# A change to a kernel

A Trainium2 kernel in raw Bass. Each change is traced through the code before it is run; then its result is given, and at the end why.

## The inputs

From the reference program:

~~~python
D_MODEL = 1024
BATCH = 1
SEQ = 256
DEPTH = 1
D_MIX = D_MODEL
ATTN_WIDTH = D_MIX // 2
HGRN_WIDTH = D_MIX - ATTN_WIDTH
ATTN_HEAD_DIM = 64
N_Q_HEADS = ATTN_WIDTH // ATTN_HEAD_DIM
N_KV_HEADS = 2
KV_WIDTH = N_KV_HEADS * ATTN_HEAD_DIM
WINDOW = 128
ATTN_BLOCK = 128
HGRN_HEAD_DIM = 128
N_HGRN_HEADS = HGRN_WIDTH // HGRN_HEAD_DIM
HGRN_CHUNK = 64
N_EXPERTS = 32
TOP_K = 4
D_EXPERT = D_MODEL
SWIGLU_LIMIT = 7.0
SWIGLU_ALPHA = 1.702
LN_EPS = 1e-5
RMS_EPS = 1e-6
DEEPNORM_ALPHA = (2.0 * DEPTH) ** 0.25
DEEPNORM_BETA = (8.0 * DEPTH) ** -0.25
IN_WIDTHS = (ATTN_WIDTH, KV_WIDTH, KV_WIDTH, HGRN_WIDTH, HGRN_WIDTH, HGRN_WIDTH, HGRN_WIDTH, HGRN_WIDTH)
IN_COLS = sum(IN_WIDTHS)
IN_SPLITS = tuple(int(c) for c in np.cumsum(IN_WIDTHS)[:-1])
kernel_name = 'hymba_swa_hgrn2_moe_encoder'
_drawn_inputs = setup_inputs
def setup_inputs(seed: int = 0) -> dict:
    key = jax.random.key(seed)
    ks = jax.random.split(key, 20)
    f32 = jnp.float32
    nrm = lambda k, shape, sc: jax.random.normal(k, shape, f32) * sc
    col_scale = jnp.concatenate([
        jnp.full((w,), sc, f32) for w, sc in zip(
            IN_WIDTHS, (1.0, 1.0, DEEPNORM_BETA, 1.0, DEEPNORM_BETA, 1.0, 1.0, 1.0))])
    return {
        'x': nrm(ks[0], (BATCH, SEQ, D_MODEL), 1.0),
        'emb_ln_g': 1.0 + nrm(ks[1], (D_MODEL,), 0.02),
        'emb_ln_b': nrm(ks[2], (D_MODEL,), 0.02),
        'w_in': nrm(ks[3], (DEPTH, D_MODEL, IN_COLS), D_MODEL ** -0.5) * col_scale,
        'attn_sink': nrm(ks[4], (DEPTH, N_Q_HEADS), 0.5),
        'hgrn_lb_logits': nrm(ks[5], (2, DEPTH + 1, HGRN_WIDTH), 0.1),
        'hgrn_norm_g': 1.0 + nrm(ks[6], (DEPTH, HGRN_WIDTH), 0.02),
        'w_out': nrm(ks[7], (DEPTH, D_MIX, D_MODEL), D_MIX ** -0.5 * DEEPNORM_BETA),
        'ln1_g': 1.0 + nrm(ks[8], (DEPTH, D_MODEL), 0.02),
        'ln1_b': nrm(ks[9], (DEPTH, D_MODEL), 0.02),
        'w_router': nrm(ks[10], (DEPTH, D_MODEL, N_EXPERTS), D_MODEL ** -0.5),
        'b_router': nrm(ks[11], (DEPTH, N_EXPERTS), 0.01),
        'w_up': nrm(ks[12], (DEPTH, N_EXPERTS, D_MODEL, 2 * D_EXPERT), D_MODEL ** -0.5),
        'b_up': nrm(ks[13], (DEPTH, N_EXPERTS, 2 * D_EXPERT), 0.01),
        'w_down': nrm(ks[14], (DEPTH, N_EXPERTS, D_EXPERT, D_MODEL), D_EXPERT ** -0.5 * DEEPNORM_BETA),
        'b_down': nrm(ks[15], (DEPTH, N_EXPERTS, D_MODEL), 0.01),
        'ln2_g': 1.0 + nrm(ks[16], (DEPTH, D_MODEL), 0.02),
        'ln2_b': nrm(ks[17], (DEPTH, D_MODEL), 0.02),
    }
def setup_inputs(seed=0):
    import zlib
    import numpy as np
    out = dict(_drawn_inputs(seed))
    spreads = {}
    factors = {'attn_sink': 4.59,
     'hgrn_norm_g': 4.64,
     'b_router': 2.935,
     'b_up': 8.0,
     'b_down': 8.0,
     'ln2_g': 2.864,
     'ln2_b': 2.874}
    for name, (base, spread) in spreads.items():
        noise = np.random.default_rng([zlib.crc32(name.encode()), seed]).standard_normal(out[name].shape)
        drawn = base * np.exp(spread * noise) if base else spread * noise
        out[name] = __import__('jax').numpy.asarray(drawn.astype(out[name].dtype))
    for name, factor in factors.items():
        out[name] = (out[name] * factor).astype(out[name].dtype)
    return out
~~~

## The kernel

This version passes the check below. Parts that the changes do not touch are left out, as marked.

~~~python
from contextlib import ExitStack
import concourse.bass as bass
# ... lines 3 to 8 stand in the diff
ACT = mybir.ActivationFunctionType
AX_X = mybir.AxisListType.X
P = 128
TOPK = 4
WINDOW = 128
HG_CHUNK = 64
# ... lines 15 to 19 left out
SLOTS = 64
def counted(eng, sem):
    state = {"n": 0}
    def tick(ins):
        state["n"] += 1
        ins.then_inc(sem, 1)
    def settle():
        eng.wait_ge(sem, state["n"])
    def link(ins):
        tick(ins)
        settle()
    return link, tick, settle, state
def encoder_layer(nc, x, emb_ln_g, emb_ln_b, w_in, attn_sink, hgrn_lb_logits, hgrn_norm_g, w_out,
                  ln1_g, ln1_b, w_router, b_router, w_up, b_up, w_down, b_down, ln2_g, ln2_b, out):
    D = x.shape[2]
    KT = D // P
    TT = x.shape[1] // P
    TOK = TT * P
    NE = w_router.shape[2]
    FF = w_down.shape[2]
# ... lines 40 to 44 left out
    NC = TOK // HG_CHUNK
    NPASS = NE + TOK * TOPK // (SLOTS + 1) + 1
    NPASS += NPASS % 2
    UPC, DNC = KT, KT // 2
    CHUNKS = UPC + DNC
    CW = 2 * FF
# ... lines 51 to 54 left out
    UNITS = [(n, h) for n, _, w in GROUPS for h in range(w // 256)]
    UI = {u: i for i, u in enumerate(UNITS)}
    WBUF = 3
    with ExitStack() as ctx:
        def sb(name, shape, dt=F32):
            return ctx.enter_context(nc.sbuf_tensor(name, shape, dt))
        def sem(name):
            return ctx.enter_context(nc.semaphore(name))
        bank = [ctx.enter_context(nc.psum_tensor(f"bank{i}", [P, 512], F32)) for i in range(8)]
        with nc.sbuf_tensor("ring_r", [P, CHUNKS, CW], F32R) as ring_r, \
                nc.sbuf_tensor("wbuf_r", [P, WBUF, 4096], F32R) as wbuf_r, \
                nc.sbuf_tensor("hT_r", [P, KT, TOK], F32R) as hT_r:
            pass
        ring = sb("ring", [P, CHUNKS, CW])
        wbuf = sb("wbuf", [P, WBUF, 4096])
        hT = sb("hT", [P, KT, TOK])
# ... lines 71 to 76 left out
        score = [wide(0), wide(1)]
        probT = [wide(2), wide(3)]
        state = ring[:, 2, :].rearrange("p (d i n) -> p d i n", d=2, i=2)
        state3 = ring[:, 3, 0:1024].rearrange("p (d n) -> p d n", d=2)
# ... lines 81 to 90 stand in the diff
        route = hT[:, :, :].rearrange("p k n -> p (k n)")
        hot = route[:, 0:2 * TT * TOPK * NE].rearrange("p (m t j e) -> p m t j e", m=2, t=TT, j=TOPK)
        pick = route[:, 512:512 + TT * SLOTS].rearrange("p (t n) -> p t n", t=TT)
        gpick = route[:, 640:640 + TT * 2 * SLOTS].rearrange("p (t n) -> p t n", t=TT)
        keyp, gatep = (route[:, o:o + TT * NPASS].rearrange("p (t n) -> p t n", t=TT) for o in (1024, 1152))
        keyT = route[0:NE, 1280:1280 + TOK]
        dlt = route[0:NE, 1536:1536 + 3 * NPASS].rearrange("p (i n) -> p i n", i=3)
        h_high = ring_r[:, 2, :].rearrange("p (k n) -> p k n", k=KT)
# ... lines 99 to 101 left out
        def w_raw(u):
            return wbuf[:, u % WBUF, 0:2048]
        lnp = sb("lnp", [P, 2, D])
        kpad = lnp[:, 0, :].rearrange("p (g o n) -> p g o n", g=NG, o=2)
        catm = sb("cat", [P, TT * D])
        cat = catm[:, :].rearrange("p (t n) -> p t n", t=TT)
        mixa = sb("mixa", [P, 4 * NH * TOK])
# ... lines 109 to 112 left out
        side = [mixa[:, 0:CW], wbuf[:, 1, 0:CW], wbuf[:, 1, CW:2 * CW], mixa[:, CW:2 * CW], catm[:, :]]
        SIDE = CHUNKS - len(side)
        va = sb("va", [P, TT, P])
        ident = sb("ident", [P, P])
# ... lines 117 to 120 left out
        dist = sb("dist", [P, TT, TOK])
        iota_s = sb("iota_s", [P, 2, SLOTS])
# ... lines 123 to 126 left out
        wr = sb("wr", [P, KT, NE])
# ... lines 128 to 130 left out
        embT = sb("embT", [P, 2, KT])
# ... lines 132 to 152 left out
        gate = sb("gate", [P, TT, NE])
        key = sb("key", [P, TT, NE])
        cnt = sb("cnt", [NE, 8])
        esel = sb("esel", [P, NPASS])
# ... lines 157 to 166 stand in the diff
                 "kpT_ready aT_ready S_ready chunk_used picked put_ps gath_done xg_ready xT_ps actT_ps "
                 "scat_done scat_read put_ready xT_ready actT_ready y_ready glu_ready sig_ready act_ready "
                 "acc_ready stored dve_step act_step pool_step tail_step").split()
# ... lines 170 to 173 left out
        chunk_in = [sem(f"chunk_in{i}") for i in range(CHUNKS)]
# ... lines 175 to 193 left out
        def job_is_done(eng, j):
            eng.wait_ge(s["job_done"], J[j] + 1)
# ... lines 196 to 205 left out
        def unit_is_done(eng, name, half=1):
            eng.wait_ge(s["proj_done"], UI[name, half if (name, 1) in UI else 0] + 1)
# ... lines 208 to 216 left out
            return proj_bank(name, c)[:, :].rearrange("p (h n) -> p h n", h=2)
        def chunk_of(d, i):
            return i if d == 0 else NC - 1 - i
# ... lines 220 to 226 stand in the diff
        def load_chunk(sp, e, c, aside=False):
            dst = side[c - SIDE] if aside else ring[:, c, :]
# ... lines 229 to 237 stand in the diff
            for t in range(TT):
                sp.dma_start(X[:, t, :], x_v[:, t, :]).then_inc(s[f"x_in{t}"], 16)
            for u, (name, h) in enumerate(UNITS):
                if u >= WBUF:
                    sp.wait_ge(s["proj_done"], u - WBUF + 1)
# ... lines 243 to 246 left out
                sp.dma_start(w_raw(u).rearrange("p (k n) -> p k n", k=KT),
                             w_in_v[:, :, c0:c0 + 256]).then_inc(win_in[u % WBUF], 16)
            for i in range(2):
                sp.wait_ge(s["proj_done"], len(UNITS) - 2 + i)
                sp.dma_start(wbuf[:, 1 + i, :].rearrange("p (k n) -> p k n", k=4),
                             w_out_v[:, 4 * i:4 * i + 4, :]).then_inc(s["wout_in"], 16)
# ... lines 253 to 262 left out
            sp.wait_ge(s["job_done"], J["o", 1, 0] + 1)
# ... lines 264 to 266 left out
            sp.wait_ge(s["rec_cat"], TT)
            load_chunk(sp, 0, 3)
            load_chunk(sp, 0, SIDE + 3, aside=True)
# ... lines 270 to 277 stand in the diff
            sp.wait_ge(s["x1_ready"], 2 * TT)
            sp.dma_start(lnp[:, 0, :], ln2_g[0].partition_broadcast(P)).then_inc(s["ln2_in"], 16)
            sp.dma_start(lnp[:, 1, :], ln2_b[0].partition_broadcast(P)).then_inc(s["ln2_in"], 16)
            def replaces(p, c):
                sp.wait_ge(s["chunk_used"], p * CHUNKS + c + 1)
# ... lines 283 to 285 left out
            for c in range(SIDE, CHUNKS):
# ... lines 287 to 291 left out
            for c in range(SIDE, CHUNKS):
# ... lines 293 to 298 left out
            npass = sp.value_load(plan[0:1, NPASS:NPASS + 1], min_val=NE, max_val=NPASS - 1)
            with sp.Fori(4, npass) as p:
                e = sp.value_load(plan[0:1, bass.ds(p, 1)], min_val=0, max_val=NE - 1)
                for c in range(CHUNKS):
                    replaces(p - 1, c)
                    load_chunk(sp, e, c)
            for t in range(TT):
                for n in range(2):
                    w = slice(n * D // 2, (n + 1) * D // 2)
# ... lines 308 to 311 left out
        def _(pool):
            link, _, _, _ = counted(pool, s["pool_step"])
            const, _, _, _ = counted(pool, s["consts"])
# ... lines 315 to 317 left out
            link(g.memset(ident[:, :], 0.0))
            const(g.affine_select(out=ident[:, :], in_=ident[:, :], compare_op=ALU.not_equal, fill=1.0, base=0,
# ... lines 320 to 331 left out
            link(g.iota(dist[:, :, :], pattern=[[-P, TT], [1, TOK]], base=0, channel_multiplier=-1,
                        allow_small_or_imprecise_dtypes=True))
            link(g.affine_select(out=dist[:, :, :], in_=dist[:, :, :], compare_op=ALU.is_ge, fill=FAR,
                                 base=WINDOW, pattern=[[P, TT], [-1, TOK]], channel_multiplier=1))
            const(g.affine_select(out=dist[:, :, :], in_=dist[:, :, :], compare_op=ALU.is_ge, fill=-FAR,
                            base=WINDOW, pattern=[[-P, TT], [1, TOK]],
                            channel_multiplier=-1))
            const(g.iota(iota_s[:, :, :], pattern=[[0, 2], [1, SLOTS]], base=0, channel_multiplier=0,
# ... lines 340 to 342 left out
            const(g.memset(esel[:, :], 0.0))
            const(g.memset(putT[:, :], 0.0))
            low, _, _, _ = counted(pool, s["low_ready"])
            padded, _, _, _ = counted(pool, s["pad_ready"])
            for u in range(len(UNITS)):
                high_is_ready(pool, u)
                low(g.tensor_tensor(w_part(u, 0), w_raw(u), w_part(u, 1).bitcast(F32), ALU.subtract))
            for d in range(2):
                job_is_done(pool, ("kpT", d, TT - 1))
                for o in range(2):
                    padded(g.memset(kpt(d, o)[(1 - o) * HG_CHUNK:(2 - o) * HG_CHUNK, :, :], 0.0))
            zero, _, _, _ = counted(pool, s["zeroed"])
# ... lines 355 to 360 stand in the diff
            a = nc.scalar
            link, tick, settle, _ = counted(act, s["act_step"])
            act.dma_start(rows[0:16, :], hgrn_lb_logits.rearrange("d i (h p) -> (d i h) p", p=P)).then_inc(s["rows_in"], 16)
            act.dma_start(rows[16:24, :], emb_ln_g.rearrange("(k p) -> k p", p=P)).then_inc(s["rows_in"], 16)
            act.dma_start(rows[24:32, :], emb_ln_b.rearrange("(k p) -> k p", p=P)).then_inc(s["rows_in"], 16)
            def ln_std(n, t):
                act.wait_ge(s["var_ready"], 2 * n + t + 1)
                a.activation(rstd[:, t:t + 1], mv[:, t, 1:2], ACT.Sqrt, bias=epsc[:, 0:1]).then_inc(s["std_ready"], 1)
            def preload(f):
                link(a.activation(warm[:, :], epsc[:, 0:1], f))
            def turned(kind, t, i):
                job_is_done(act, (kind, t, i))
                read(a.copy(hT[:, 4 * i:4 * i + 4, t * P:(t + 1) * P],
                            job_bank((kind, t, i))[:, :].rearrange("p (k n) -> p k n", k=4)), (kind, t, i))
            act.wait_ge(s["consts"], EPS_CONSTS)
# ... lines 376 to 378 left out
            def high(u):
                act.wait_ge(win_in[u % WBUF], 16 * (u // WBUF + 1))
                a.copy(w_part(u, 1), w_raw(u)).then_inc(s["high_act"], 1)
            high(0)
            act.wait_ge(s["hT_params"], 1)
            for t in range(TT):
                job_is_done(act, ("hT", t, 0))
                for k in range(4):
                    ins = a.activation(hT[:, k, t * P:(t + 1) * P], job_bank(("hT", t, 0))[:, k * P:(k + 1) * P],
                                       ACT.Identity, bias=embT[:, 1, k:k + 1], scale=embT[:, 0, k:k + 1])
                    tick(ins)
                settle()
                read(a.copy(h_high[:, 0:4, t * P:(t + 1) * P], hT[:, 0:4, t * P:(t + 1) * P]), ("hT", t, 0))
# ... lines 392 to 404 left out
            def log_gate(d):
                act.wait_ge(s["logf_ready"], d + 1)
                a.activation(hg[d]["C"], hg[d]["qe"], ACT.Ln).then_inc(s["logf_in"], 1)
            def exps(d):
                act.wait_ge(s["exps_in"], 2 * d + 1)
                a.activation(hg[d]["qrel"], hg[d]["A"], ACT.Exp).then_inc(s["k_ready"], 1)
                a.activation(hg[d]["krel"], hg[d]["A"], ACT.Exp, scale=-1.0).then_inc(s["k_ready"], 1)
                act.wait_ge(s["exps_in"], 2 * d + 2)
                a.activation(hg[d]["kp"], hg[d]["Dl"], ACT.Exp).then_inc(s["k_ready"], 1)
                a.activation(hg[d]["qe"], hg[d]["C"], ACT.Exp).then_inc(s["k_ready"], 1)
            def probs(b):
                act.wait_ge(s["mx_ready"], b + 1)
                for j in range(QPG):
                    sc = score[b % 2][:, j * TOK:(j + 1) * TOK]
                    tick(a.activation(sc, sc, ACT.Exp, bias=nm[:, b % 2, j:j + 1], scale=DH ** -0.5,
# ... lines 420 to 445 left out
            a.copy(tiles_of(q4, 1), pair("qa", 1)).then_inc(proj_read[GI["qa"]], 1)
# ... lines 447 to 470 left out
            def cat_turned(i):
                job_is_done(act, ("catT", i, 0))
                read(a.copy(hT[:, 2 * i:2 * i + 2, :].rearrange("p k n -> p (k n)"), job_bank(("catT", i, 0))[:, :]),
# ... lines 474 to 477 left out
            for t in range(TT):
                job_is_done(act, ("o", t, 0))
                for h in range(NH):
                    w = slice(h * P, (h + 1) * P)
# ... lines 482 to 485 left out
                a.activation(rr[:, t, :], ssq[:, t, :], ACT.Sqrt, bias=epsc[:, 1:2], scale=1.0 / P).then_inc(s["rms_std"], 1)
                if t == 0:
                    job_is_done(act, ("catT", 2, 0))
                    read(a.copy(hT[:, 4:8, 0:P], job_bank(("catT", 2, 0))[:, :].rearrange("p (k n) -> p k n", k=4)),
# ... lines 490 to 497 left out
            for t in range(TT):
                a.activation(g4[:, t, :], m8[:, t, 0:TOPK], ACT.Exp, bias=nm0[:, t:t + 1],
                             accum_out=gs[:, t:t + 1]).then_inc(s["g4_ready"], 1)
            def tokens_in(p):
                act.wait_ge(s["gath_done"], p + 1)
                a.copy(xg, bank[0][:, :]).then_inc(s["xg_ready"], 1)
                act.wait_ge(s["xT_ps"], p + 1)
                a.copy(xT.rearrange("p (c i) s -> p i c s", c=2),
                       bank[1][:, :].rearrange("p (i c s) -> p i c s", i=4, c=2)).then_inc(s["xT_ready"], 1)
            def expert_pass(p, last=False):
                for n in range(2):
                    act.wait_ge(s["glu_ready"], 2 * p + n + 1)
                    w = slice(n * 256, n * 256 + 256)
                    a.activation(sig[:, w], glu[:, w], ACT.Sigmoid, scale=SIG_ALPHA).then_inc(s["sig_ready"], 1)
                if last:
                    preload(ACT.Sqrt)
                act.wait_ge(s["put_ps"], p + 2)
                a.copy(putT[:, :], bank[2][:, 0:TOK]).then_inc(s["put_ready"], 1)
                act.wait_ge(s["actT_ps"], p + 1)
                a.copy(actT, bank[3][:, :]).then_inc(s["actT_ready"], 1)
# ... lines 518 to 531 stand in the diff
                expert_pass(p)
            expert_pass(last_pass, last=True)
            for t in range(TT):
                ln_std(2, t)
        @block.vector
        def _(dve):
            v = nc.vector
            link, tick, settle, vstate = counted(dve, s["dve_step"])
            def norm_stats(src, t):
                for h in range(2):
                    tick(v.bn_stats(st[:, t, h, :], src[:, t, h * 512:(h + 1) * 512]))
# ... lines 543 to 548 left out
            for t in range(TT):
# ... lines 550 to 553 left out
                v.tensor_scalar(X[:, t, :], X[:, t, :], mv[:, t, 0:1], rstd[:, t:t + 1], ALU.subtract,
                                ALU.mult).then_inc(s["h_ready"], 1)
            dve.wait_ge(s["lb_ps"], 1)
# ... lines 557 to 559 left out
            for t in range(TT):
                job_is_done(dve, ("hT", t, 1))
                for k in range(4):
                    tick(v.tensor_scalar(hT[:, 4 + k, t * P:(t + 1) * P], job_bank(("hT", t, 1))[:, k * P:(k + 1) * P],
                                         embT[:, 0, 4 + k:5 + k], embT[:, 1, 4 + k:5 + k], ALU.mult, ALU.add))
                settle()
                tt = slice(t * P, (t + 1) * P)
                read(v.tensor_copy(h_high[:, 4:8, tt], hT[:, 4:8, tt]), ("hT", t, 1))
            for t in range(TT):
                tt = slice(t * P, (t + 1) * P)
                for i in range(2):
                    k4 = slice(4 * i, 4 * i + 4)
                    job_is_read(dve, ("hT", t, i))
                    v.tensor_tensor(h_low[:, k4, tt], hT[:, k4, tt], h_high[:, k4, tt].bitcast(F32),
                                    ALU.subtract).then_inc(s["h_split"], 1)
            link(v.tensor_tensor(lbs[:, :, :], lbt[:, :, 0, :], lbt[:, :, 1, :], ALU.max))
# ... lines 576 to 581 stand in the diff
            link(v.tensor_tensor(lbs[:, :, :], lbe[:, :, 0, :], lbe[:, :, 1, :], ALU.add))
            link(v.reciprocal(lbs[:, :, :], lbs[:, :, :]))
            link(v.tensor_tensor(lb[:, :, :], lbe[:, :, 0, :], lbs[:, :, :], ALU.mult))
            link(v.tensor_scalar(oml[:, :, :], lb[:, :, :], -1.0, 1.0, ALU.mult, ALU.add))
            job_is_done(dve, ("hT", 1, 1))
            dve.wait_ge(s["emb_in"], 32)
            for t in range(TT):
                link(v.tensor_tensor(X[:, t, :], X[:, t, :], lnp[:, 0, :], ALU.mult))
                link(v.tensor_tensor(X[:, t, :], X[:, t, :], lnp[:, 1, :], ALU.add))
            link(v.memset(kpad, 0.0))
            unit_is_done(dve, "kv")
            for g in range(NG):
                for o in range(2):
                    tick(v.tensor_copy(kpad[o * DH:(o + 1) * DH, g, o, :], proj_bank("kv", 0)[g * DH:(g + 1) * DH, 0:TOK]))
            tick(v.tensor_copy(va[:, :, :], proj_bank("kv", 1)[:, 0:TOK].rearrange("p (t n) -> p t n", t=TT)))
            settle()
            dve.sem_inc(proj_read[GI["kv"]], 1)
            def cseq(ap):
                return ap.rearrange("p (c n) -> p c n", n=HG_CHUNK)
            def gates(d):
                dve.wait_ge(proj_read[GI[f"zf{d}"]], 1)
                B = hg[d]
                for h in range(NH):
                    w = slice(h * TOK, (h + 1) * TOK)
                    tick(v.tensor_scalar(B["qe"][:, w], B["k"][:, w], oml[:, d, h:h + 1], lb[:, d, h:h + 1], ALU.mult, ALU.add))
                settle()
                v.tensor_scalar(B["k"], B["qe"], -1.0, 1.0, ALU.mult, ALU.add).then_inc(s["logf_ready"], 1)
            def rescaled(d):
                B = hg[d]
                dve.wait_ge(s["logf_in"], d + 1)
                way = slice(None, None, -1) if d else slice(None)
                link(v.tensor_tensor_scan(B["C"][:, way], scanm, B["C"][:, way], 0.0, ALU.mult, ALU.add))
                last, ref = (HG_CHUNK - 1, HG_CHUNK // 2) if d == 0 else (0, HG_CHUNK - 1 - HG_CHUNK // 2)
                C3 = cseq(B["C"])
                shape = [P, NH * NC, HG_CHUNK]
                v.tensor_tensor(cseq(B["A"]), C3, C3[:, :, ref:ref + 1].broadcast_to(shape),
                                ALU.subtract).then_inc(s["exps_in"], 1)
                v.tensor_tensor(cseq(B["Dl"]), C3[:, :, last:last + 1].broadcast_to(shape), C3,
                                ALU.subtract).then_inc(s["exps_in"], 1)
            def q_in():
# ... lines 622 to 626 left out
                dve.sem_inc(proj_read[GI["qh"]], 1)
            def scaled(d):
                B = hg[d]
                dve.wait_ge(s["k_ready"], 4 * d + 4)
                last = HG_CHUNK - 1 if d == 0 else 0
                tick(v.tensor_copy(decay[:, d, :], cseq(B["qe"])[:, :, last]))
# ... lines 633 to 662 left out
            def mixed(b):
# ... lines 664 to 673 left out
                dve.sem_inc(s["attn_cat"], 1)
                dve.sem_inc(job_read[J["pv", b, 0] % 4], 1)
# ... lines 676 to 727 left out
            dve.sem_inc(proj_read[GI["zg"]], 1)
# ... lines 729 to 731 left out
            for t in range(TT):
# ... lines 733 to 740 left out
                dve.sem_inc(s["rec_cat"], 1)
                dve.sem_inc(job_read[J["o", t, 0] % 4], 1)
# ... lines 743 to 745 left out
            def logits(t):
                dve.wait_ge(s["logit_done"], t + 1)
                link(v.tensor_tensor(lg[:, t, :], bank[4 + t][:, 0:NE], br[:, :], ALU.add))
# ... lines 749 to 752 left out
            for t in range(TT):
                for n in range(2):
                    dve.wait_ge(s["mix_done"], 2 * t + n + 1)
                    w = slice(n * 512, n * 512 + 512)
                    tick(v.scalar_tensor_tensor(out=X[:, t, w], in0=X[:, t, w], scalar=DEEP_ALPHA,
                                                in1=bank[4 + 2 * t + n][:, :], op0=ALU.mult, op1=ALU.add))
# ... lines 759 to 762 left out
                for n in range(2):
                    w = slice(n * 512, n * 512 + 512)
                    tick(v.scalar_tensor_tensor(out=X[:, t, w], in0=X[:, t, w], scalar=mv[:, t, 0:1],
                                                in1=lnp[:, 0, w], op0=ALU.subtract, op1=ALU.mult))
# ... lines 767 to 770 left out
                    v.scalar_tensor_tensor(out=X[:, t, w], in0=X[:, t, w], scalar=rstd[:, t:t + 1],
                                           in1=lnp[:, 1, w], op0=ALU.mult, op1=ALU.add).then_inc(s["x1_ready"], 1)
# ... lines 773 to 775 left out
            dve.sem_inc(s["top_ready"], 1)
            four = [P, TT, TOPK, NE]
            for t in range(TT):
                tick(v.tensor_tensor(hot[:, 0, t, :, :], iota_s[:, 0:1, 0:NE].broadcast_to([P, TOPK, NE]),
                                     i8f[:, t, 0:TOPK].unsqueeze(2).broadcast_to([P, TOPK, NE]), ALU.is_equal))
            settle()
            v.tensor_reduce(mask[:, :, :], hot[:, 0, :, :, :].rearrange("p t j e -> p t e j"), AX_X,
                            ALU.add).then_inc(s["mask_ready"], 1)
            dve.wait_ge(s["mask_ready"], 1)
            dve.wait_ge(s["rank_done"], 1)
            link(v.scalar_tensor_tensor(out=key[:, :, :], in0=bank[6][:, 0:TT * NE].rearrange("p (t e) -> p t e", t=TT),
                                        scalar=NOT_HERE, in1=mask[:, :, :], op0=ALU.add, op1=ALU.mult))
            v.tensor_scalar(key[:, :, :], key[:, :, :], -NOT_HERE, None, ALU.add).then_inc(s["key_ready"], 1)
# ... lines 789 to 795 stand in the diff
            for t in range(TT):
                tick(v.tensor_tensor(hot[:, 1, t, :, :], hot[:, 0, t, :, :],
                                     g4[:, t, :].unsqueeze(2).broadcast_to([P, TOPK, NE]), ALU.mult))
            settle()
            v.tensor_reduce(gate[:, :, :], hot[:, 1, :, :, :].rearrange("p t j e -> p t e j"), AX_X,
                            ALU.add).then_inc(s["gate_ready"], 1)
            link(v.tensor_copy(cnt[:, 0:1], bank[7][0:NE, 0:1]))
            for i in range(1, TOK // SLOTS):
                tick(v.tensor_scalar(cnt[:, i:i + 1], cnt[:, 0:1], float(SLOTS * i + 1), None, ALU.is_ge))
            settle()
# ... lines 806 to 812 stand in the diff
            link(v.scalar_tensor_tensor(out=dlt[:, 2, :], in0=dlt[:, 0, :], scalar=cnt[:, 4:5], in1=dlt[:, 1, :],
# ... lines 814 to 821 stand in the diff
                tick(v.tensor_scalar(acc[:, t, :], X[:, t, :], DEEP_ALPHA, None, ALU.mult))
            dve.wait_ge(s["plan_ps"], 1)
            v.tensor_copy(plan[0:1, 0:NPASS], bank[4][0:1, 0:NPASS]).then_inc(s["plan_ready"], 1)
            v.tensor_scalar(plan[0:1, NPASS:NPASS + 1], bank[4][0:1, NPASS:NPASS + 1], float(NE), None,
                            ALU.add).then_inc(s["plan_ready"], 1)
            v.tensor_scalar(plan[0:1, NPASS + 1:NPASS + 2], bank[4][0:1, NPASS:NPASS + 1], float(NE - 1), None,
                            ALU.add).then_inc(s["plan_ready"], 1)
            tick(v.tensor_copy(keyp[:, :, :], bank[6][:, 128:128 + TT * NPASS].rearrange("p (t n) -> p t n", t=TT)))
            tick(v.tensor_copy(gatep[:, :, :], bank[6][:, 256:256 + TT * NPASS].rearrange("p (t n) -> p t n", t=TT)))
            settle()
            dve.sem_inc(s["scat_read"], 1)
            done = vstate["n"]
            def scattered(p, q):
                dve.wait_ge(s["scat_done"], 4 * p + q + 1)
                w = slice((q % 2) * 512, (q % 2) * 512 + 512)
                v.tensor_tensor(acc[:, q // 2, w], acc[:, q // 2, w], bank[4 + q][:, :], ALU.add).then_inc(s["scat_read"], 1)
            def expert_pass(p, here, following, last=False):
                dve.wait_ge(s["put_ps"], p + 1)
                for t in range(TT):
                    v.tensor_scalar(gpick[:, t, :], iota_s[:, :, :].rearrange("p a n -> p (a n)"),
                                    keyp[:, t, here], gatep[:, t, here],
                                    ALU.is_equal, ALU.mult).then_inc(s["picked"], 1)
                dve.wait_ge(s["gath_done"], p + 1)
                dve.wait_ge(s["chunk_used"], p * CHUNKS + 2)
                for t in range(0 if last else TT):
                    v.tensor_scalar(pick[:, t, :], iota_s[:, 0, :], keyp[:, t, following], None,
                                    ALU.is_equal).then_inc(s["picked"], 1)
                if not last:
                    v.tensor_copy(bsel[:, :], esel[:, following].broadcast_to([P, SLOTS])).then_inc(s["picked"], 1)
                for n in range(2):
                    dve.wait_ge(s["chunk_used"], p * CHUNKS + UPC)
                    pair = bank[n][:, :].rearrange("p (f two) -> p f two", two=2)
                    w = slice(n * 256, n * 256 + 256)
                    v.tensor_scalar(glu[:, w], pair[:, :, 0], LIMIT, None, ALU.min).then_inc(s["glu_ready"], 1)
                    v.tensor_scalar(lin[:, w], pair[:, :, 1], LIMIT, -LIMIT, ALU.min, ALU.max).then_inc(s["dve_step"], 1)
                for n in range(2):
                    w = slice(n * 256, n * 256 + 256)
                    dve.wait_ge(s["dve_step"], done + 4 * p + 2 + n)
                    dve.wait_ge(s["glu_ready"], 2 * p + n + 1)
                    v.scalar_tensor_tensor(out=lin[:, w], in0=lin[:, w], scalar=1.0, in1=glu[:, w],
                                           op0=ALU.add, op1=ALU.mult).then_inc(s["dve_step"], 1)
                    dve.wait_ge(s["dve_step"], done + 4 * p + 3 + n)
# ... lines 864 to 871 stand in the diff
                    scattered(p, q)
            dve.wait_ge(s["plan_ready"], 3)
            npass = dve.value_load(plan[0:1, NPASS:NPASS + 1], min_val=NE, max_val=NPASS - 1)
            expert_pass(0, slice(0, 1), slice(1, 2))
            last_pass = dve.value_load(plan[0:1, NPASS + 1:NPASS + 2], min_val=NE - 1, max_val=NPASS - 2)
            with dve.Fori(1, last_pass) as p:
                expert_pass(p, bass.ds(p, 1), bass.ds(p + 1, 1))
            expert_pass(last_pass, bass.ds(last_pass, 1), None, last=True)
            _, t3, s3, _ = counted(dve, s["tail_step"])
            dve.wait_ge(s["ln2_in"], 32)
            for t in range(TT):
                for n in range(2):
                    dve.wait_ge(s["scat_done"], 4 * npass + 2 * t + n + 1)
# ... lines 885 to 887 left out
            for t in range(TT):
                dve.wait_ge(s["var_ready"], 2 * TT + t + 1)
                for n in range(2):
                    w = slice(n * 512, n * 512 + 512)
                    t3(v.scalar_tensor_tensor(out=acc[:, t, w], in0=bank[4 + 2 * t + n][:, :], scalar=mv[:, t, 0:1],
                                              in1=lnp[:, 0, w], op0=ALU.subtract, op1=ALU.mult))
# ... lines 894 to 896 left out
                for n in range(2):
                    w = slice(n * 512, n * 512 + 512)
                    v.scalar_tensor_tensor(out=acc[:, t, w], in0=acc[:, t, w], scalar=rstd[:, t:t + 1],
                                           in1=lnp[:, 1, w], op0=ALU.mult, op1=ALU.add).then_inc(s["acc_ready"], 1)
        @block.tensor
        def _(pe):
            mm = nc.tensor.matmul
            tr = nc.tensor.transpose
            pe.wait_ge(s["consts"], IDENT_CONSTS)
            def turn(b, src, tiles):
                for n, (t, k) in enumerate(tiles):
                    ins = tr(b[:, n * P:(n + 1) * P], src[:, t, k * P:(k + 1) * P], ident[:, :])
                return ins
            def keep_warm(b, n):
                for _ in range(n):
                    mm(b[:, 0:P], ident[:, :], ident[:, :], start=True, stop=True)
            WARM = {("hT", 0, 0): 14, ("x1T", 1, 0): 3, ("x1T", 1, 1): 4}
            def project(name, half):
# ... lines 915 to 919 left out
                w_low, w_high = (w_part(u, i).rearrange("p (k n) -> p k n", k=KT) for i in range(2))
                def products(outs, columns=True):
                    for i, (wp, hp) in enumerate(((w_high, h_high), (w_high, h_low), (w_low, h_high))):
# ... lines 923 to 928 left out
                        for k in range(KT):
                            for out, wc, hc in outs:
                                ops = (wp[:, k, wc], hp[:, k, hc])
                                ins = mm(out, *(ops if columns else ops[::-1]), start=(i == 0 and k == 0),
                                         stop=(i == 2 and k == KT - 1))
                    return ins
                tiles = [slice(i * P, (i + 1) * P) for i in range(2)]
                side_by = slice(half * 256, half * 256 + 256)
                if name in ("zf0", "zf1", "qh", "qa"):
                    ins = products([(proj_bank(name, c)[:, side_by], tiles[c], slice(0, TOK)) for c in range(2)])
# ... lines 939 to 945 left out
                ins.then_inc(s["proj_done"], 1)
            def mix_out(t, part_, n):
                if part_ == 0 and n == 0:
                    pe.wait_ge(proj_read[GI["zg" if t == 0 else "ih"]], 1)
                    pe.wait_ge(s["wout_in"], 32)
# ... lines 951 to 978 left out
            for step in STEPS:
# ... lines 980 to 1003 left out
                if step == ("hT", 1, 0):
                    pe.wait_ge(s["rows_in"], 48)
                    tr(bank[7][:, 0:32], rows[:, :], ident[0:32, 0:32]).then_inc(s["lb_ps"], 1)
                if kind == "hT":
                    pe.wait_ge(s["h_ready"], d + 1)
# ... lines 1009 to 1028 left out
                elif kind == "pT":
                    pe.wait_ge(s["prob_ready"], d + 1)
                    for q in range(2):
                        for kt in range(TT):
                            src = score[d % 2][:, (2 * i + q) * TOK + kt * P:(2 * i + q) * TOK + (kt + 1) * P]
                            ins = tr(b[:, q * TOK + kt * P:q * TOK + (kt + 1) * P], src, ident[:, :])
                elif kind == "pv":
# ... lines 1036 to 1038 left out
                    for q in range(QPG):
                        for kt in range(TT):
                            ins = mm(b[:, q * DH:(q + 1) * DH],
                                     probT[d % 2][:, q * TOK + kt * P:q * TOK + (kt + 1) * P],
                                     va[:, kt, g * DH:(g + 1) * DH], start=(kt == 0), stop=(kt == TT - 1))
                elif kind == "kpT":
                    pe.wait_ge(s["kpT_ready"], d + 1)
                    for h in range(NH):
                        ins = tr(b[:, h * P:(h + 1) * P], hg[d]["kp"][:, h * TOK + i * P:h * TOK + (i + 1) * P], ident[:, :])
                elif kind == "aT":
                    pe.wait_ge(s["aT_ready"], 2 * d + 2)
                    for h in range(NH):
                        w = slice(h * TOK + i * P, h * TOK + (i + 1) * P)
                        ins = mm(b[:, h * P:(h + 1) * P], hg[d]["krel"][:, w], hg[d]["qrel"][:, w], start=True, stop=True)
                elif kind == "kv":
# ... lines 1054 to 1057 left out
                    for h in range(NH):
                        w = slice(h * P, (h + 1) * P)
                        ins = mm(b[:, w], kpt(d, c % 2)[:, c // 2, w], ih[:, c // 2, w], start=True, stop=True)
                elif kind == "o":
                    ins = recur(b, d)
                ins.then_inc(s["job_done"], 1)
            keep_warm(bank[6], 7)
            pe.wait_ge(s["mask_ready"], 1)
            pe.wait_ge(s["consts"], CONSTS)
            mm(bank[6][:, 0:NE], below[:, :], mask[:, 0, :], start=True, stop=True)
            mm(bank[6][:, NE:2 * NE], ones[:, :], mask[:, 0, :], start=True, stop=False)
            mm(bank[6][:, NE:2 * NE], below[:, :], mask[:, 1, :], start=False, stop=True)
            for t in range(TT):
                ins = mm(bank[7][0:NE, 0:1], mask[:, t, :], ones[:, 0:1], start=(t == 0), stop=(t == TT - 1))
            ins.then_inc(s["rank_done"], 1)
            def places():
                pe.wait_ge(s["gate_ready"], 1)
                pe.wait_ge(s["ex_ready"], 1)
                for t in range(TT):
                    tr(bank[5][0:NE, t * P:(t + 1) * P], key[:, t, :], ident[:, :])
                    tr(bank[5][0:NE, TOK + t * P:TOK + (t + 1) * P], gate[:, t, :], ident[:, :])
                mm(bank[7][0:NE, 1:2], below[0:NE, 0:NE], cnt[:, 4:5], start=True, stop=True).then_inc(s["route_done"], 1)
            def passes():
                pe.wait_ge(s["sel_ready"], 1)
                for t in range(TT):
                    w = slice(t * P, (t + 1) * P)
                    o = slice(128 + t * NPASS, 128 + (t + 1) * NPASS)
                    mm(bank[6][:, o], keyT[:, w], esel[0:NE, :], start=True, stop=False)
                    mm(bank[6][:, o], ones[0:NE, :], base[:, :], start=False, stop=True)
                    mm(bank[6][:, 256 + t * NPASS:256 + (t + 1) * NPASS], putT[0:NE, w], esel[0:NE, :], start=True, stop=True)
                mm(bank[4][0:1, 0:NPASS], part[0:NE, 0:1], esel[0:NE, :], start=True, stop=True)
                mm(bank[4][0:1, NPASS:NPASS + 1], cnt[:, 4:5], ones[0:NE, 0:1], start=True, stop=True).then_inc(s["plan_ps"], 1)
            def gather():
                for t in range(TT):
                    for c in range(2):
                        ins = mm(bank[0][c * SLOTS:(c + 1) * SLOTS, :], pick[:, t, :], X[:, t, c * 512:(c + 1) * 512],
                                 start=(t == 0), stop=(t == TT - 1))
                ins.then_inc(s["gath_done"], 1)
            def gather_turned(p):
                pe.wait_ge(s["xg_ready"], p + 1)
                for i in range(4):
                    ins = tr(bank[1][:, i * P:(i + 1) * P], xg[:, i * P:(i + 1) * P], ident[:, :])
# ... lines 1100 to 1106 stand in the diff
                if c >= SIDE and isinstance(p, int) and p in (0, 2):
                    pe.wait_ge(side_in[c - SIDE], 16 if p == 0 else 32)
                    return side[c - SIDE]
                pe.wait_ge(chunk_in[c], 16 * p + 16 if c < SIDE or not isinstance(p, int) else 16)
                return ring[:, c, :]
            def hidden(p, last):
                pe.wait_ge(s["xT_ready"], p + 1)
                for k in range(KT):
                    wk = weights(p, k)
                    for n in range(2):
                        for c in range(2):
                            ins = mm(bank[n][c * SLOTS:(c + 1) * SLOTS, :], xT[:, k, :],
                                     wk[:, c * FF + n * 512:c * FF + (n + 1) * 512], start=(k == 0), stop=(k == KT - 1))
                    ins.then_inc(s["chunk_used"], 1)
# ... lines 1121 to 1127 stand in the diff
                                   bup[:, c * FF + n * 512:c * FF + (n + 1) * 512], start=False, stop=False)
                    if isinstance(p, int) and (p, k) == (0, 4):
                        passes()
                    if last and k == 3:
                        pe.wait_ge(s["scat_read"], 4 * p + 1)
# ... lines 1133 to 1146 stand in the diff
                for t in range(TT):
                    ins = tr(bank[2][:, t * P:(t + 1) * P], gpick[:, t, :], ident[:, :])
                ins.then_inc(s["put_ps"], 1)
                if last:
# ... lines 1151 to 1157 stand in the diff
                    gather()
                else:
                    keep_warm(bank[0], 4)
                pe.wait_ge(s["actT_ready"], p + 1)
# ... lines 1162 to 1172 stand in the diff
            for t in range(TT):
                for hh in range(2):
                    job_is_read(pe, ("x1T", t, hh))
            keep_warm(bank[0], 4)
            pe.wait_ge(s["picked"], TT + 1)
            gather()
            pe.sem_inc(s["put_ps"], 1)
# ... lines 1180 to 1184 left out
            for c in range(SIDE, CHUNKS):
                pe.sem_inc(chunk_in[c], 32)
            npass = pe.value_load(plan[0:1, NPASS:NPASS + 1], min_val=NE, max_val=NPASS - 1)
            last_pass = pe.value_load(plan[0:1, NPASS + 1:NPASS + 2], min_val=NE - 1, max_val=NPASS - 2)
# ... lines 1189 to 1195 stand in the diff
        'w_router', 'b_router', 'w_up', 'b_up', 'w_down', 'b_down', 'ln2_g', 'ln2_b']
_OUTS = [((1, 256, 1024), 'float32')]
def kernel(**inputs):
# ... lines 1199 to 1215 left out
~~~

## The check

Each version is built for the chip and then run in the instruction-level simulator with its race detector on. The run must end, and the outputs must be finite and agree with the reference within bounds. A version can fail by a data race, a semaphore race, a deadlock, NaN or inf, wrong values, a read of memory that it has not written, or a refusal by the build. The simulator fills memory that was never written with NaN and refuses most reads of bytes that still belong to an earlier tile. The race detector takes semaphore waits and drains, with what follows from them, as order. Queue order serves between TensorE's matmuls and transposes, except in the row-tile case below; on another engine it does not order a compute instruction's write after an earlier compute instruction's read, whatever the distance. It also counts as data races, when nothing orders them, two engines on one PSUM bank and 32-partition quadrant, reads included; two matmuls from different row tiles of one tiling mode into one bank and quadrant; and two Pool instructions in which different Q7 cores both read or both write the same 16 partitions, the cores being counted from each operand's start partition. A wait on an engine's compute instruction covers its earlier compute instructions. Most reads of SBUF or PSUM bytes last written under another tensor's name are refused, padding included.

## Change 1, to the kernel above

~~~diff
--- before.py
+++ after.py
@@ -3,6 +3,7 @@
 from concourse import mybir
 F32 = mybir.dt.float32
 F32R = mybir.dt.float32r
+BF16 = mybir.dt.bfloat16
 I32 = mybir.dt.int32
 U32 = mybir.dt.uint32
 ALU = mybir.AluOpType
@@ -81,10 +82,11 @@
         scanm = wide(7)
         def S(d, i):
             return state[:, d, i, :] if i < 2 else state3[:, d, :]
-        bup = wbuf[:, 0, 0:2 * FF]
-        ysb = wbuf[:, 0, 2048:3072]
-        xT = wbuf[:, 0, 3072:3584].rearrange("p (k s) -> p k s", k=KT)
-        actT = wbuf[:, 0, 3584:4096]
+        ysb = wbuf[:, 0, 1024:1536]
+        xT = wbuf[:, 0, 1536:2048].rearrange("p (k s) -> p k s", k=KT)
+        actT = wbuf[:, 0, 2048:2560]
+        braw = wbuf[0:3 * NE, 0, 2048:4096]
+        bup = wbuf[:, 0, 0:1024].bitcast(BF16)
         acc = wbuf[:, 2, 0:TT * D].rearrange("p (t n) -> p t n", t=TT)
         glu, lin, sig, act_ = (wbuf[:, 2, TT * D + i * 512:TT * D + (i + 1) * 512] for i in range(4))
         X = sb("X", [P, TT, D])
@@ -157,10 +159,11 @@
         base = sb("base", [NE, NPASS])
         plan = sb("plan", [1, NPASS + 2], I32)
         xg = dist[:, :, :].rearrange("p t n -> p (t n)")
-        bsel = sb("bsel", [P, SLOTS])
+        bsel = sb("bsel", [P, SLOTS], BF16)
+        trio = sb("trio", [P, NE])
         putT = sb("putT", [P, TOK])
         names = ("x_in0 x_in1 emb_in rows_in high_act high_dve low_ready h_split ln1_in ln2_in par_in "
-                 "wout_in bias_in zeroed consts h_ready lb_ps proj_done job_done logf_ready logf_in exps_in "
+                 "wout_in bias_in bup_in bup_ready zeroed consts h_ready lb_ps proj_done job_done logf_ready logf_in exps_in "
                  "k_ready var_ready std_ready zg_sig mx_ready prob_ready attn_cat rec_cat rms_std mix_half "
                  "pad_ready mix_done hT_params x1_ready logit_done top_ready g4_ready mask_ready gate_ready "
                  "rank_done ex_ready route_done key_ready sel_ready plan_ps plan_ready lbm_ready lb_exp "
@@ -220,7 +223,7 @@
         w_in_v = w_in[0].rearrange("(k p) n -> p k n", p=P)
         w_out_v = w_out[0].rearrange("(k p) n -> p k n", p=P)
         up_v = w_up[0].rearrange("e (k p) n -> e k p n", p=P)
-        dn_v = w_down[0].rearrange("e (a i p) n -> e i p a n", a=2, p=P)
+        dn_v = w_down[0].rearrange("e (i p a) n -> e i p (a n)", p=P, a=2)
         x_v = x[0].rearrange("(t p) n -> p t n", p=P)
         out_v = out[0].rearrange("(t p) n -> p t n", p=P)
         block = ctx.enter_context(nc.Block())
@@ -229,9 +232,7 @@
             if c < UPC:
                 src = up_v[e, c] if isinstance(e, int) else up_v[bass.ds(e, 1), c].rearrange("a p n -> (a p) n")
             else:
-                dst = dst.rearrange("p (a n) -> p a n", a=2)
-                src = dn_v[e, c - UPC] if isinstance(e, int) else \
-                    dn_v[bass.ds(e, 1), c - UPC].rearrange("o p a n -> (o p) a n")
+                src = dn_v[e, c - UPC] if isinstance(e, int) else dn_v[bass.ds(e, 1), c - UPC].rearrange("o p n -> (o p) n")
             sp.dma_start(dst, src).then_inc(side_in[c - SIDE] if aside else chunk_in[c], 16)
         @block.sync
         def _(sp):
@@ -270,8 +271,10 @@
             sp.wait_ge(s["job_done"], J["catT", 3, 0] + 1)
             load_chunk(sp, 0, SIDE + 4, aside=True)
             sp.wait_ge(s["zeroed"], 2)
-            sp.dma_start(bup[0:NE, :], b_up[0]).then_inc(s["bias_in"], 16)
-            sp.dma_start(ysb[0:NE, :], b_down[0]).then_inc(s["bias_in"], 16)
+            for i in range(3):
+                sp.dma_start(braw[i * NE:(i + 1) * NE, :], b_up[0]).then_inc(s["bup_in"], 16)
+            for c in range(2):
+                sp.dma_start(ysb[c * SLOTS:c * SLOTS + NE, :], b_down[0][:, c * 512:(c + 1) * 512]).then_inc(s["bias_in"], 16)
             for c in range(SIDE, CHUNKS):
                 if c not in EARLY:
                     load_chunk(sp, 1, c)
@@ -355,6 +358,15 @@
             pool.wait_ge(s["proj_done"], len(UNITS))
             zero(g.memset(bup, 0.0))
             zero(g.memset(ysb, 0.0))
+            pool.wait_ge(s["bup_in"], 48)
+            bias, _, _, _ = counted(pool, s["bup_ready"])
+            second, third = slice(NE, 2 * NE), slice(2 * NE, 3 * NE)
+            bias(g.tensor_copy(bup[0:3 * NE, :], braw))
+            bias(g.tensor_tensor(braw, braw, bup[0:3 * NE, :], ALU.subtract))
+            bias(g.tensor_copy(bup[second, :], braw[second, :]))
+            bias(g.tensor_copy(bup[third, :], braw[third, :]))
+            bias(g.tensor_tensor(braw[third, :], braw[third, :], bup[third, :], ALU.subtract))
+            bias(g.tensor_copy(bup[third, :], braw[third, :]))
         CONSTS, EPS_CONSTS, IDENT_CONSTS = 12, 2, 3
         @block.scalar
         def _(act):
@@ -518,14 +530,13 @@
                 if not last:
                     tokens_in(p + 1)
                 act.wait_ge(s["chunk_used"], (p + 1) * CHUNKS)
-                for n in range(1 if last else 2):
-                    a.copy(ysb[:, n * 512:(n + 1) * 512], bank[2 + n][:, :]).then_inc(s["y_ready"], 1)
+                a.copy(ysb, bank[2][:, :]).then_inc(s["y_ready"], 1)
             tokens_in(0)
             preload(ACT.Sigmoid)
             act.wait_ge(s["plan_ready"], 3)
             act.wait_ge(s["bias_in"], 32)
             act.sem_inc(s["put_ready"], 1)
-            act.sem_inc(s["y_ready"], 2)
+            act.sem_inc(s["y_ready"], 1)
             last_pass = act.value_load(plan[0:1, NPASS + 1:NPASS + 2], min_val=NE - 1, max_val=NPASS - 2)
             expert_pass(0)
             with act.Fori(1, last_pass) as p:
@@ -576,6 +587,8 @@
             v.tensor_tensor(lbe[:, :, :, :], lbt[:, :, :, :],
                             lbs[:, :, :].unsqueeze(2).broadcast_to([P, 2, 2, NH]), ALU.subtract).then_inc(s["lbm_ready"], 1)
             dve.wait_ge(s["consts"], CONSTS)
+            link(v.tensor_tensor(trio[:, :], ident[:, 0:NE], ident[:, NE:2 * NE], ALU.add))
+            link(v.tensor_tensor(trio[:, :], trio[:, :], ident[:, 2 * NE:3 * NE], ALU.add))
             link(v.scalar_tensor_tensor(out=dist[:, :, :], in0=dist[:, :, :], scalar=-1.0, in1=dist[:, :, :],
                                         op0=ALU.mult, op1=ALU.min))
             dve.wait_ge(s["lb_exp"], 1)
@@ -789,7 +802,7 @@
             dve.wait_ge(s["key_ready"], 1)
             for t in range(TT):
                 v.tensor_scalar(pick[:, t, :], iota_s[:, 0, :], key[:, t, 0:1], None, ALU.is_equal).then_inc(s["picked"], 1)
-            v.tensor_copy(bsel[:, :], ident[:, 0:1].broadcast_to([P, SLOTS])).then_inc(s["picked"], 1)
+            v.tensor_copy(bsel[:, :], trio[:, 0:1].broadcast_to([P, SLOTS])).then_inc(s["picked"], 1)
             dve.wait_ge(s["g4_ready"], TT)
             link(v.reciprocal(gs[:, :], gs[:, :]))
             link(v.tensor_tensor(g4[:, :, :], g4[:, :, :], gs[:, :].unsqueeze(2).broadcast_to([P, TT, TOPK]), ALU.mult))
@@ -806,7 +819,8 @@
             v.tensor_reduce(cnt[:, 4:5], cnt[:, 1:4], AX_X, ALU.add).then_inc(s["ex_ready"], 1)
             dve.wait_ge(s["route_done"], 1)
             tick(v.tensor_copy(keyT, bank[5][0:NE, 0:TOK]))
-            tick(v.tensor_copy(putT[0:NE, :], bank[5][0:NE, TOK:2 * TOK]))
+            for c in range(2):
+                tick(v.tensor_copy(putT[c * SLOTS:c * SLOTS + NE, :], bank[5][0:NE, TOK:2 * TOK]))
             link(v.tensor_scalar(cnt[:, 5:6], bank[7][0:NE, 1:2], float(NE), None, ALU.add))
             link(v.tensor_scalar(dlt[:, 0, :], iota_s[0:NE, 0, 0:NPASS], cnt[:, 5:6], None, ALU.subtract))
             link(v.tensor_scalar(dlt[:, 1, :], dlt[:, 0, :], 0.0, None, ALU.is_ge))
@@ -814,8 +828,9 @@
                                         op0=ALU.is_lt, op1=ALU.mult))
             link(v.tensor_scalar(dlt[:, 0, :], dlt[:, 0, :], 1.0, -float(SLOTS), ALU.add, ALU.mult))
             tick(v.tensor_tensor(base[:, :], dlt[:, 0, :], dlt[:, 2, :], ALU.mult))
-            tick(v.tensor_copy(esel[0:NE, NE:NPASS], dlt[:, 2, NE:NPASS]))
-            tick(v.tensor_copy(esel[0:NE, 0:NE], ident[0:NE, 0:NE]))
+            for i in range(3):
+                tick(v.tensor_copy(esel[i * NE:(i + 1) * NE, NE:NPASS], dlt[:, 2, NE:NPASS]))
+            tick(v.tensor_copy(esel[:, 0:NE], trio[:, :]))
             settle()
             dve.sem_inc(s["sel_ready"], 1)
             for t in range(TT):
@@ -864,8 +879,6 @@
                     dve.wait_ge(s["sig_ready"], 2 * p + n + 1)
                     v.tensor_tensor(act_[:, w], lin[:, w], sig[:, w], ALU.mult).then_inc(s["act_ready"], 1)
                 if last:
-                    dve.wait_ge(s["chunk_used"], (p + 1) * CHUNKS)
-                    v.tensor_copy(ysb[:, 512:1024], bank[3][:, :]).then_inc(s["y_ready"], 1)
                     return
                 dve.wait_ge(s["scat_read"], 4 * p + 1)
                 for q in range(4):
@@ -1100,7 +1113,8 @@
                 ins.then_inc(s["xT_ps"], 1)
             def scatter(start=True, stop=True):
                 for q in range(4):
-                    mm(bank[4 + q][:, :], putT[:, (q // 2) * P:(q // 2 + 1) * P], ysb[:, (q % 2) * 512:(q % 2 + 1) * 512],
+                    r = slice((q % 2) * SLOTS, (q % 2 + 1) * SLOTS)
+                    mm(bank[4 + q][:, :], putT[r, (q // 2) * P:(q // 2 + 1) * P], ysb[r, :],
                        start=start, stop=stop).then_inc(s["scat_done"], 1)
             NPICK = 2 * TT + 1
             def weights(p, c):
@@ -1121,7 +1135,7 @@
                     if k == 0:
                         if isinstance(p, int) and p == 0:
                             places()
-                            pe.wait_ge(s["bias_in"], 32)
+                            pe.wait_ge(s["bup_ready"], 6)
                         for n in range(2):
                             for c in range(2):
                                 mm(bank[n][c * SLOTS:(c + 1) * SLOTS, :], bsel[:, :],
@@ -1133,14 +1147,14 @@
                         for q in range(4):
                             mm(bank[4 + q][:, :], ident[:, :], acc[:, q // 2, (q % 2) * 512:(q % 2 + 1) * 512],
                                start=True, stop=False)
-                        pe.wait_ge(s["y_ready"], 2 * p + 2)
+                        pe.wait_ge(s["y_ready"], p + 1)
                         pe.wait_ge(s["put_ready"], p + 1)
                         scatter(start=False, stop=False)
             def expert_pass(p, last=False):
                 hidden(p, last)
                 if not last:
                     pe.wait_ge(s["scat_read"], 4 * p + 1)
-                    pe.wait_ge(s["y_ready"], 2 * p + 2)
+                    pe.wait_ge(s["y_ready"], p + 1)
                     pe.wait_ge(s["put_ready"], p + 1)
                     scatter()
                 pe.wait_ge(s["picked"], NPICK * p + TT + 1 + TT)
@@ -1151,7 +1165,7 @@
                     keep_warm(bank[3], 12)
                 pe.wait_ge(s["act_ready"], 2 * p + 2)
                 for i in range(4):
-                    ins = tr(bank[3][:, i * P:(i + 1) * P], act_[:, i * P:(i + 1) * P], ident[:, :])
+                    ins = tr(bank[3][:, i * P:(i + 1) * P], act_[:, (i // 2) * 256 + i % 2:(i // 2 + 1) * 256:2], ident[:, :])
                 ins.then_inc(s["actT_ps"], 1)
                 if not last:
                     pe.wait_ge(s["picked"], NPICK * p + 2 * TT + 2 + TT)
@@ -1162,11 +1176,12 @@
                 pe.wait_ge(s["put_ready"], p + 2)
                 for i in range(DNC):
                     wk = weights(p, UPC + i)
-                    for n in range(2):
+                    for a in range(2):
+                        at = (i % 2 * 2 + a) * P + i // 2 * SLOTS
                         for c in range(2):
-                            ins = mm(bank[2 + n][c * SLOTS:(c + 1) * SLOTS, :], actT[:, i * P + c * SLOTS:i * P + (c + 1) * SLOTS],
-                                     wk[:, c * D + n * 512:c * D + (n + 1) * 512],
-                                     start=(i == 0), stop=(i == DNC - 1))
+                            ins = mm(bank[2][c * SLOTS:(c + 1) * SLOTS, :], actT[:, at:at + SLOTS],
+                                     wk[:, a * D + c * 512:a * D + (c + 1) * 512],
+                                     start=(i == 0 and a == 0), stop=(i == DNC - 1 and a == 1))
                     ins.then_inc(s["chunk_used"], 1)
                     if i == 1 and not last:
                         gather_turned(p + 1)
@@ -1189,7 +1204,7 @@
             with pe.Fori(3, last_pass) as p:
                 expert_pass(p)
             expert_pass(last_pass, last=True)
-            pe.wait_ge(s["y_ready"], 2 * npass + 2)
+            pe.wait_ge(s["y_ready"], npass + 1)
             pe.wait_ge(s["put_ready"], npass + 1)
             scatter(start=False)
 _INS = ['x', 'emb_ln_g', 'emb_ln_b', 'w_in', 'attn_sink', 'hgrn_lb_logits', 'hgrn_norm_g', 'w_out', 'ln1_g', 'ln1_b',
~~~

### Trace

1. Hunks in order.
- `BF16` added.
- `wbuf[:,0]` re-cut in fp32 columns: `bup` 0:1024 (bf16, 2048 wide), `ysb` 1024:1536, `xT` 1536:2048, `actT` 2048:2560, `braw` 2048:4096 on partitions 0-95.
- `bsel` becomes bf16; new `trio` [128,32]; semaphores `bup_in`, `bup_ready`.
- `dn_v` and `load_chunk`: partition p of chunk i holds rows 256i+2p+a.
- SP: three `b_up` loads, two `b_down` loads.
- Pool: six-instruction bf16 split of the bias.
- ACT: one `ysb` copy per pass; `y_ready` seed 1.
- DVE: `trio` built; `bsel`, `putT`, `esel` replicated; last-pass copy of `bank[3]` removed.
- PE: `scatter` slices 64 rows; `bup_ready` wait; `y_ready` targets; strided `act_` transposes; down projection into `bank[2]` only.

2. Bias split. SP waits `zeroed` ≥ 2, which follows `proj_done` = `len(UNITS)`, then loads `braw`; Pool waits `bup_in` ≥ 48, the total of three DMAs. `bias` is a `link`, so each Pool instruction waits for the one before. `bup[0:96]` = hi; `braw` -= hi; rows 32-63 and 64-95 get mid; rows 64-95 subtract mid and get lo. Rows 96-127 keep the memset zero. Operands of each instruction share a start partition (0, 32 or 64). PE waits `bup_ready` ≥ 6, six links. All are SBUF operands, legal for GpSimd.

3. Does `actT` overwrite `braw` too early? Both cover columns 2048:2560. ACT writes `actT` after `actT_ps` ≥ 1, issued by PE after `hidden(0)`, which contains `pe.wait_ge(s["bup_ready"], 6)`. That wait closes it. `xT` at 1536:2048 overlaps neither `braw` nor `bup`; its first write follows `gath_done`, long after the `w_raw` uses of slot 0.

4. Selectors. `trio[p,e]` = 1 for p = e, e+32, e+64; rows 96-127 are 0. It is written after `consts` ≥ `CONSTS` and linked. `bsel` from `trio[:,0]` or `esel[:,following]` holds 0/1, exact in bf16, so the matmul sums hi+mid+lo into fp32 PSUM. `esel` rows 0-95 of columns 32:NPASS get `dlt[:,2]`; rows 96-127 keep the Pool memset. NPASS = 32+15+1 = 48. A bf16 matmul inside an fp32 group is an SBUF×SBUF→PSUM matmul with matching operand dtypes; whether the builder objects is not shown.

5. Bias scatter. `b_down` half c lands in `ysb[64c:64c+32]`, the rest zero; `bias_in` totals 32, which ACT waits for before seeding `y_ready`. `putT` rows 0-31 and 64-95 get the transposed gates; other rows hold the memset. In pass 0, q reads rows 64(q%2).. of both: gates × bias half q%2. Values agree.

6. Down projection indices. `act_` partition (c,slot), column j holds feature 512c+j (bank n, pairs, `w` = 256n). Transpose i takes columns (i//2)·256 + i%2 step 2: 128 columns, partition p = column 256(i//2)+2p+i%2. For chunk i, `at` = (2(i%2)+a)·128 + 64(i//2): block 2(i%2)+a, half c = i//2, feature 512(i//2)+256(i%2)+2p+a = 256i+2p+a. Check i=3, a=1: at = 384+64 = 448, feature 768+2p+1, equal to the `dn_v` row. Output `bank[2]` partitions 64c.. hold slots × columns 512c... `start` is set at i=0, a=0 for both c, on quadrants 0-1 and 2-3; the Trainium skill page "PSUM — Partial Sum Buffer" states groups in different quadrants of one bank are independent. `gpick` uses `iota_s` twice, so `putT` rows 64-127 repeat rows 0-63, as the sliced scatter needs.

7. `y_ready`. Seed 1, pass p raises it to p+2. PE in pass p waits p+1, the copy of pass p-1; the final wait is npass+1, reached after pass npass-1. ACT's write of `ysb` waits `chunk_used` ≥ 12(p+1), a TensorE increment after the scatter that read `ysb`. The next `put` transpose into `bank[2]` follows the `y_ready` ≥ p+1 wait, in `expert_pass` or, on the last pass, at k == 3. The removed DVE block took one `chunk_used` wait and one increment; the new targets account for it. `pe.wait_ge(put_ready, p+2)` orders ACT's read of `bank[2]` before the down matmuls.

8. Row tiles in `scatter`. Operands now have K = 64, starting at partition 0 for even q and 64 for odd q; the Trainium skill page "TensorE: Matmul & The Clock Gate" states the row tile follows the operands' start partition. Per call: q=0 `bank[4]` tile 0, q=1 `bank[5]` tile 64, q=2 `bank[6]` tile 0, q=3 `bank[7]` tile 64. Each bank always receives the same tile, on every pass, so no two 64-row tiles meet in one bank.

9. Neighbours in the same banks with other tilings. Pass 0: `places()` writes `bank[7]` with K=32, `passes()` writes `bank[6]` and `bank[4]` with K=32. The scatter waits `scat_read` ≥ 1, which DVE raises after `plan_ps`, the last matmul of `passes()`, so these are covered by a semaphore. Last pass, k == 3: four full-array `ident` matmuls write `bank[4..7]` with start=True, then `scatter(start=False)` follows after waits on `y_ready` and `put_ready`, neither of which covers the `ident` matmuls. For `bank[5]` and `bank[7]` a 128-row matmul is followed by a row-64 tile with queue order only. Is this a counted race? The rule names two row tiles of one tiling mode; these are of two modes, and the 128-row matmul occupies rows 64-127 too. The same TensorE page states matmuls start and end in program order. The statement that queue order fails across row tiles leaves some room for a stricter reading.

10. Read-after-read and write-after-read across row tiles on TensorE: `putT` and `ysb` are rewritten by ACT after `put_ps` and `chunk_used`, increments on later full-array or column-tiled instructions. A wait on an engine's compute instruction covers its earlier compute instructions, so the row-64 scatter reads are covered. The final scatter follows `y_ready` ≥ npass+1, itself behind `chunk_used`, and so behind the k == 3 scatter. `scat_done` still rises by 4 per call; DVE reads `bank[4+q]` after ≥ 4p+q+1. With q=0 and q=1 on different row tiles, completion stays in program order, so each count names one matmul.

11. DVE copies that move partitions: `putT[64:96]` from `bank[5][0:32]`, `esel[32:64]`, `esel[64:96]` from `dlt` at 0-31. Each is single-input, 32 partitions, quadrant-aligned; all are settled before `sel_ready`. Space grows by 128 bytes for `trio` and falls by 128 for `bsel`.

12. Weighing. Indices, counts and the `braw`/`actT` overlap all close. The riskiest new access is the row-64 scatter into `bank[5]` and `bank[7]` behind the full-array `ident` matmuls, closed by `r = slice((q % 2) * SLOTS, ...)` pairing each bank `4 + q` with a single 64-row tile and by TensorE queue order across modes. Second is the ordering of `scat_done` increments across row tiles, third a builder refusal of the bf16 matmul. The version is expected to pass.

Verdict before the run: it passes the check (chance of passing: 72 in 100).

### Result

The version passed the check. It also gave the right result on a Trainium2 chip.

## Why change 1 passed

A near version failed with a data race:

~~~text
PsumBankConflict: PSUM bank conflict (core 0): Activation READ(bank2) and the earlier DVE READ(bank2) both use PSUM bank 2, partitions 0-31, and nothing orders them: the earlier instruction is DVE instruction #767 and engine Activation is only synchronized with DVE instructions through #766.
Prior Instruction I-1379 : DVE TensorCopy wait:S[chunk_used]>=R[DVE_tmp_1376] out=[dt.float32@wbuf_set+1280:[[12288, 128], [1, 256]]] in=[dt.float32@bank2_set+256:[[512, 128], [1, 256]]]  update:S[y_ready]++1
[cut]
~~~

From that version to this one:

~~~diff
--- before.py
+++ after.py
@@ -531,6 +531,5 @@
                     tokens_in(p + 1)
                 act.wait_ge(s["chunk_used"], (p + 1) * CHUNKS)
-                w = slice(0, 256 if last else 512)
-                a.copy(ysb[:, w], bank[2][:, w]).then_inc(s["y_ready"], 1)
+                a.copy(ysb, bank[2][:, :]).then_inc(s["y_ready"], 1)
             tokens_in(0)
             preload(ACT.Sigmoid)
@@ -881,6 +880,4 @@
                     v.tensor_tensor(act_[:, w], lin[:, w], sig[:, w], ALU.mult).then_inc(s["act_ready"], 1)
                 if last:
-                    dve.wait_ge(s["chunk_used"], (p + 1) * CHUNKS)
-                    v.tensor_copy(ysb[:, 256:512], bank[2][:, 256:512]).then_inc(s["y_ready"], 1)
                     return
                 dve.wait_ge(s["scat_read"], 4 * p + 1)
@@ -1208,5 +1205,5 @@
                 expert_pass(p)
             expert_pass(last_pass, last=True)
-            pe.wait_ge(s["y_ready"], npass + 2)
+            pe.wait_ge(s["y_ready"], npass + 1)
             pe.wait_ge(s["put_ready"], npass + 1)
             scatter(start=False)
~~~

The near version broke in the evacuation of the down projection. The change moves its output from `bank[2 + n]` into `bank[2]` alone. The earlier kernel split the last pass's copy between ScalarE (`bank[2]`) and VectorE (`bank[3]`), two separate banks. The near version kept that split inside one bank: ScalarE read `bank[2][:, w]` with `w = slice(0, 256 if last else 512)`, and VectorE read `bank[2][:, 256:512]`. Each waited only on `chunk_used` ≥ `(p + 1) * CHUNKS`, which orders each after TensorE but not after the other.

The message names that pair: DVE TensorCopy I-1379 reading `bank2_set+256`, and an Activation read of bank 2, partitions 0-31. The Activation instruction is cut off; it is likely the `ysb[:, w]` copy.

The rule is in the check's statement and in the Trainium skill page "PSUM — Partial Sum Buffer": two engines on one bank and quadrant collide, reads and disjoint columns included, with an error status and mostly wrong read data. Message and page agree. No chip run of the near version is shown.

This version has `a.copy(ysb, bank[2][:, :])` on every pass, no VectorE copy, and `pe.wait_ge(s["y_ready"], npass + 1)`. Every remaining printed read of `bank[2]` in the expert passes is ScalarE's.

The trace in hindsight. The forecast was right. Step 7 decided it through the `y_ready` recount and the removed VectorE block, but it treated that removal as counting only. It never said that a second reader of `bank[2]` would collide, and step 12 ranked the row-64 scatter as riskiest.

The simulator run settles step 9's doubt for the detector (full-array matmul, then a row-64 tile) and step 4's doubt about the bf16 matmul in the build. The chip run gave the right result.

Step 3 leaned on a left-out line: TensorE's call of `expert_pass(0)`, which runs `hidden(0)`. Step 10 assumed in-order `scat_done` increments across row tiles.

To carry over. When a change merges a matmul output from two PSUM banks into one, list every engine that evacuates it: a column split between ScalarE and VectorE that was safe across banks now needs a single reader, readers on different 32-partition quadrants, or a semaphore between the two.
